# A change to a kernel

A Trainium2 kernel in raw Bass. Each change is traced through the code before it is run; then its result is given, and at the end why.

## The inputs

From the reference program:

~~~python
D_MODEL = 1024
BATCH = 1
SEQ = 256
DEPTH = 1
GRID_W = 64
CTX_LEN = 256
HEAD_DIM = 128
N_Q_HEADS = 8
N_KV_HEADS = 2
Q_PER_KV = N_Q_HEADS // N_KV_HEADS
Q_BLOCK = 128
ROPE_THETA = 10000.0
GLA_HEADS = 4
GLA_DK = D_MODEL // (2 * GLA_HEADS)
GLA_DV = D_MODEL // GLA_HEADS
GLA_GATE_RANK = 16
GLA_GATE_NORM = 16.0
GLA_CHUNK = 64
D_FF = 4 * D_MODEL
EPS = 1e-6
IN_SIZES = (
    N_KV_HEADS * HEAD_DIM,
    N_KV_HEADS * HEAD_DIM,
    GLA_HEADS * GLA_DK,
    GLA_HEADS * GLA_DV,
    GLA_GATE_RANK,
    GLA_GATE_RANK,
    N_Q_HEADS * HEAD_DIM,
    GLA_HEADS * GLA_DK,
    GLA_HEADS * GLA_DV,
    D_MODEL,
    D_MODEL,
)
N_CTX_GROUPS = 6
D_IN = int(sum(IN_SIZES))
IN_OFFSETS = tuple(int(o) for o in np.cumsum(IN_SIZES)[:-1])
CTX_COLS = int(sum(IN_SIZES[:N_CTX_GROUPS]))
N_MIXERS = 2
MLSTM_HEADS = 4
MLSTM_DK = 128
MLSTM_DV = D_MODEL // MLSTM_HEADS
MLSTM_CHUNK = 128
QK_WIDTH = MLSTM_HEADS * MLSTM_DK
V_WIDTH = MLSTM_HEADS * MLSTM_DV
PLE_DIM = 256
def setup_inputs(seed=0):
    out = dict(first_inputs(seed))
    for name, value in second_inputs(seed + 1).items():
        if name != "x":
            out[name + "_2"] = value
    return out
def setup_inputs(seed=0):
    import zlib
    import numpy as np
    out = dict(_drawn_inputs(seed))
    spreads = {}
    factors = {'norm1': 8.0,
     'q_norm': 39.29,
     'k_norm': 37.984,
     'b_gk_fwd': 8.0,
     'w_gk_bwd': 2.804,
     'b_gk_bwd': 8.0,
     'gla_norm': 22.524,
     'norm2': 17.589,
     'norm_ple_2': 200.0,
     'ple_gate_b_2': 200.0,
     'norm_mix_2': 44.96,
     'norm_mlp_2': 8.0,
     'mlstm_head_norm_2': 64.0,
     'p_2': 8.0,
     'mlstm_b_gates_2': 4.643,
     'ple_w_2': 8.0,
     'ple_gate_w_2': 8.0}
    for name, (base, spread) in spreads.items():
        noise = np.random.default_rng([zlib.crc32(name.encode()), seed]).standard_normal(out[name].shape)
        drawn = base * np.exp(spread * noise) if base else spread * noise
        out[name] = jnp.asarray(drawn.astype(out[name].dtype))
    for name, factor in factors.items():
        out[name] = (out[name] * factor).astype(out[name].dtype)
    return out
~~~

## The kernel

This version passes the check below. Parts that the changes do not touch are left out, as marked.

~~~python
from contextlib import ExitStack
import concourse.bass as bass
from concourse import mybir
import numpy as np
F32 = mybir.dt.float32
F32R = mybir.dt.float32r
U8 = mybir.dt.uint8
I32 = mybir.dt.int32
NO_SIGN = 0x7FFFFFFF
ALU = mybir.AluOpType
ACT = mybir.ActivationFunctionType
AX = mybir.AxisListType.X
P = 128
D = 1024
KC = D // P
T = 256
TT = T // P
NC = 512
RAW = 4
EPS = 1e-6
HD = 128
QH, KVH = 8, 2
GH = 4
DV = 256
RANK = 16
QK_SCALE = float(HD) ** -0.5
GATE_NORM = 16.0
FF_STEPS = 8
LEVELS = [128, 64, 32, 16, 8, 4, 2, 1]
LOWEST = -87.0
# ... lines 31 to 37 stand in the diff
FOUR_TILES = ("gv0", "gv1", "kv")
FEATURE_MAJOR = ("gq", "mq", "mk")
# ... lines 40 to 47 left out
SPLIT = MIXER1 + mlp_tiles("a") + MIXER2 + mlp_tiles("b") + TAIL
# ... lines 49 to 56 stand in the diff
    if n == "lr":
        return [("lr", 0)]
    if n == "gk":
        return [("b", 0), ("b", 1), ("a", 2), ("a", 3)]
    if n in FOUR_TILES:
        return [("a", t) for t in range(4)]
    if n in FEATURE_MAJOR:
        return [("b", 0), ("b", 1)]
    if n == "pw":
        return [("p", (t, j)) for j in range(2) for t in range(2)]
    return [("a", 0), ("a", 1)]
N_ATT = QH * TT
N_LVL = len(LEVELS)
PER_HEAD = N_LVL + 1
N_ITEMS = GH * PER_HEAD
# ... lines 72 to 77 stand in the diff
        self.steps, self.sums = steps, []
# ... lines 79 to 82 left out
    def group(self, n, g):
        return [("mm", n, g, q) for q in range(pieces(n, g))]
    def woven(self, n, side=(), ada=None):
        parts = [(g, q) for g in range(len(group_kinds(n))) for q in range(pieces(n, g))]
        rounds, cuts, sums = (((0, 3, 6, 9), (1, 4, 7, 10), ()) if len(parts) == 16 else
                              ((0, 2, 3, 5), (1, 3, 4, 6), ()) if ada is None else
                              ((0, 1, 2, 3), (1, 2, 3, 4), (4, 5, 6, 7)))
        after = SPLIT[SPLIT_AT[n] + 1]
# ... lines 91 to 157 left out
    return out + [m(GH - 1, 3), m(GH - 1, 4)]
# ... lines 159 to 179 stand in the diff
    a, b, c = (round(parts * i) for i in (2, 4, 6))
    p.woven("kv", lv[:a])
# ... lines 182 to 196 left out
    p.sums = []
# ... lines 198 to 206 left out
    last = lambda j, t: ("last", "a", j, t)
# ... lines 208 to 225 left out
    half = lambda i: [("round", e, i), ("cut", e, i)]
# ... lines 227 to 236 left out
    cuts = lambda n, js: [(kind, n, j) for j in js for kind in ("round", "cut")]
# ... lines 238 to 246 left out
PLAN1, PLAN2, PLAN3 = mixer1_plan(), mixer2_plan(), tail_plan()
# ... lines 248 to 256 left out
CUTS1 = [("pw", s[1]) if s[0] == "pcut" else (s[1] if s[0] == "cut" else f"ada{s[1]}", s[2])
         for s in PLAN1 if s[0] in ("cut", "ada", "pcut")]
CUTS = list(CUTS1)
# ... lines 260 to 265 stand in the diff
TURN_AT = {n: i for i, n in enumerate(TURNS)}
SHIFTED = ("n0", "n1", "n2")
# ... lines 268 to 275 stand in the diff
HEADS_OF = {x: [f"{x}{h}" for h in range(GH)] for x in ("gla", "mix")}
STAT_AT = {n: i for i, n in enumerate(["n0", "n1", "k", "q"] + HEADS_OF["gla"] + ["n2", "n3", "mix0", "mix1"]
# ... lines 278 to 282 left out
RES_AT = {"n2": 0, "n3": 4, "n4": 8, "n5": 12, "out": 16}
PIECES = [(t, j) for j in range(2) for t in range(TT)]
OUT_PIECES = [(t, j) for t in range(TT) for j in range(2)]
OUT_HALVES = [(0, NC)], [(0, NC)], [(0, NC)], [(0, NC // 2), (NC // 2, NC)]
QK_BLOCKS = (tuple(zip(range(4), (7, 6, 4, 5))), ((4, 7), (5, 6)))
# ... lines 288 to 294 stand in the diff
            return ctx.enter_context(nc.sbuf_tensor(name, shape, dt))
        def sem(name):
            return ctx.enter_context(nc.semaphore(name))
        raw = sb("raw", [P, RAW, 2, NC])
        w_hi = sb("w_hi", [P, 2, 8, NC], F32R)
        w_lo = sb("w_lo", [P, 2, 8, NC], F32R)
        act_hi = sb("act_hi", [P, KC, 2 * T], F32R)
        act_lo = sb("act_lo", [P, KC, 2 * T], F32R)
# ... lines 303 to 307 left out
        res = sb("res", [P, TT, D])
        arena = sb("arena", [P, 16, 1024])
        rows = sb("rows", [P, 2, D])
        cols = sb("cols", [P, N_COLS])
        mods = sb("mods", [P, 48, 2])
        gains = sb("gains", [P, 3, KC])
        rope = sb("rope", [P, TT, 2, HD])
        consts = sb("consts", [P, 6, P])
        lvl_mask = sb("lvl_mask", [P, N_LVL - 1, P], U8)
        stat = sb("stat", [P, 8, 16])
        mg = sb("mg", [P, 10, 16])
        gate_row = sb("gate_row", [P, 16])
# ... lines 320 to 326 stand in the diff
        def slots(first, n=1):
            return arena[:, first:first + n, :].rearrange("p s n -> p (s n)")
        def tiles2(first):
            return slots(first, 2).rearrange("p (t n) -> p t n", t=2)
        x_norm, x_norm2 = tiles2(14), tiles2(2)
        ctx_in = tiles2(10)
        junk = slots(9)
        gv = arena[:, 0:4, :]
        ada_row = slots(2, 2)
# ... lines 336 to 338 left out
        kv = slots(7, 2).rearrange("p (t n) -> p t n", t=4)
# ... lines 340 to 394 left out
        turn_y = slots(12, 2).rearrange("p (b k t) -> p b k t", b=4, t=P)
# ... lines 396 to 399 left out
        def crossed(d, m, w):
# ... lines 401 to 409 stand in the diff
                return mo[:, :, j * NC:(j + 1) * NC]
# ... lines 411 to 423 left out
        raw_in = [sem(f"raw_in{i}") for i in range(RAW)]
        ada_in = [sem(f"ada_in{p}") for p in range(EARLY_UNITS)]
        strips_done = sem("strips_done")
        unit_cut = sem("unit_cut")
# ... lines 428 to 434 stand in the diff
        small_hi_done, small_lo_done = sem("small_hi_done"), sem("small_lo_done")
# ... lines 436 to 438 left out
        silu_sig, silu_ready, mods_ready = sem("silu_sig"), sem("silu_ready"), sem("mods_ready")
        row_out, row_turned = sem("row_out"), sem("row_turned")
        ada_sum_done = sem("ada_sum_done")
        gain_ready = sem("gain_ready")
        sq_act, var_ready, guess_ready = sem("sq_act"), sem("var_ready"), sem("guess_ready")
        norm_ready = sem("norm_ready")
        turned, turn_y_dve, turn_y_act, turn_hi, turn_done = (
            sem("turned"), sem("turn_y_dve"), sem("turn_y_act"), sem("turn_hi"), sem("turn_done"))
# ... lines 447 to 479 left out
        def wait_cut(eng, u):
            eng.wait_ge(unit_cut, u + 1)
# ... lines 482 to 484 left out
        def gain_shift(name):
            return {"n0": (gains[:, 0], mods[:, 0:KC, 0]), "n1": (gains[:, 1], mods[:, 0:KC, 1]),
                    "n2": (gains[:, 2], mods[:, 24:32, 0])}[name]
        def wait_landed(eng, round_, slot):
            eng.wait_ge(raw_in[slot], 16 * round_ + 16)
        def wait_used(eng, n):
            if n[1] == "u":
                eng.wait_ge(hid_done, UP0[n[0]] + 2 * int(n[2:]) + 2)
            elif n[1] == "d":
                eng.wait_ge(down_done, (FF_STEPS - 1) * "ab".index(n[0]) + int(n[2:]) + 1)
            else:
                last = len(group_kinds(n)) - 1
                eng.wait_ge(group_done, GROUP_AT[n, last] + 1)
# ... lines 498 to 515 stand in the diff
                    wait_cut(sp, RAW * i + (first - RAW + s))
                    sp.dma_start(raw[:, s], stream[RAW * i + (first + s)]).then_inc(raw_in[s], 16)
            for u in range(first + rounds * RAW, N_UNITS):
                wait_cut(sp, u - RAW)
                sp.dma_start(raw[:, u % RAW], stream[u]).then_inc(raw_in[u % RAW], 16)
# ... lines 521 to 523 left out
            sp.wait_ge(stored, 32 * TT)
        @block.gpsimd
        def _(pool):
            def cuts(tiles):
                for n in tiles:
                    if CUTS[UNIT_AT[n] - 1][0] not in POOL_CUTS:
# ... lines 530 to 536 stand in the diff
            pool.wait_ge(strips_done, EARLY_UNITS)
            pool.dma_start(consts[:, 1:6], a["consts"][:, 1:6]).then_inc(params_in, 16)
# ... lines 539 to 564 left out
        def _(pe):
# ... lines 566 to 586 left out
            def mm(n, g, q):
# ... lines 588 to 590 left out
                if n in ("pg0", "pg1") and q == 0:
                    pe.wait_ge(res_ready, RES_AT["n5"] + 1 + PIECES.index((i % 4 // 2, i % 2)))
# ... lines 593 to 600 stand in the diff
                    if n == "wba0":
                        pe.wait_ge(ot_lo, QH)
                    if n in ("lr", "pw"):
                        pe.wait_ge(small_lo_done, 2 if n == "lr" else 3)
                base = T if n in RIGHT_HALF else 0
# ... lines 606 to 613 stand in the diff
                    if tile in GT_TILES:
                        last = ada_fin(o, tile)
                    else:
                        pe.wait_ge(ada_sum_done, ADA_ORDER.index(tile) + 1)
# ... lines 618 to 643 left out
                elif kind == "a":
                    for k in (2 * q, 2 * q + 1):
                        if g == 0 and k % 2 == 0:
                            wait_chunks(k)
                        if n == "wo0" and k % 4 == 0:
# ... lines 649 to 666 stand in the diff
                    for k in range(4 * (q % 2), 4 * (q % 2) + 4):
# ... lines 668 to 673 left out
            def turn(name, quarters=range(4)):
                i = TURN_AT[name]
                source = res if name in SCALED_LATER else x_norm2 if name == "n2" else x_norm
                if name == "n3" and quarters[0] == 0:
                    pe.wait_ge(relu_done, UP0["b"])
                for b in quarters:
                    t, half = b % TT, b // TT
                    keep_awake(psum[3 if name == "n1" else 7], AWAKE.get((name, b), 0))
                    if name in SCALED_LATER:
                        pe.wait_ge(res_ready, RES_AT[name] + b + 1)
                        if name == "n4":
# ... lines 685 to 691 stand in the diff
                        last = pe.transpose(psum[4 + b][:, k * P:(k + 1) * P], source[:, t, c:c + P], ident)
                    last.then_inc(turned, 1)
                keep_awake(psum[3 if name == "n1" else 0], AWAKE.get((name, "end", quarters[-1]), 0))
# ... lines 695 to 962 left out
            def m_head(part, h):
# ... lines 964 to 983 left out
                elif part == "c":
# ... lines 985 to 1000 left out
                    for (d, t), parts in terms.items():
                        if t == 0:
                            continue
                        for n, (j, c) in enumerate(parts):
# ... lines 1005 to 1050 stand in the diff
                elif kind == "qkturn":
                    qk_turn(step[1])
# ... lines 1053 to 1073 left out
        def _(act):
            chained = [0]
            def chain(ins):
                chained[0] += 1
                ins.then_inc(act_chain, 1)
                act.wait_ge(act_chain, chained[0])
            def exp_ln_set():
                act.preload_act_table_set("natural_log_exp_and_others")
            def hi_part(o, i):
                return act.activation(o, i, ACT.Copy)
            def split_unit(n, j):
                t, u = SPLIT_AT[n], UNIT[n, j]
                if t >= 2 and SPLIT[t - 2][1:] == "d7":
                    if j % 2 == 0:
                        act.wait_ge(acc_done, 4 * "ab".index(SPLIT[t - 2][0]) + 2 + j)
                elif j == 0 and t >= 2:
                    wait_used(act, SPLIT[t - 2])
                wait_landed(act, u // RAW, u % RAW)
                hi_part(w_hi[:, t % 2, 2 * j:2 * j + 2], raw[:, u % RAW]).then_inc(hi_done, 1)
# ... lines 1093 to 1095 left out
            def evac(n, g):
# ... lines 1097 to 1149 left out
                act.activation(o, i, ACT.Copy, scale=scale).then_inc(evac_act, 1)
            def square_sum(name, source):
# ... lines 1152 to 1158 stand in the diff
                                         ACT.Square, accum_out=stat[:, 4, 2 * t + j:2 * t + j + 1])
# ... lines 1160 to 1184 left out
            def turn(name, quarters=range(4)):
                i, y = TURN_AT[name], turn_y
                half = T if name == "n1" else 0
                for b in quarters:
                    if name in SHIFTED and b % 2 == 0:
                        gain, shift = gain_shift(name)
# ... lines 1191 to 1197 stand in the diff
                                                 scale=gain[:, at:at + 1], bias=shift[:, at:at + 1])
                        ins.then_inc(turn_y_act, 1)
                    wait_block(act, name, b)
                    c = half + (b % TT) * P
                    hi_part(act_hi[:, 4 * (b // TT):4 * (b // TT) + 4, c:c + P], y[:, b]).then_inc(turn_hi, 1)
# ... lines 1203 to 1352 left out
            def m_gates(part):
# ... lines 1354 to 1359 left out
                elif part == 3:
                    act.wait_ge(mg_max, 1)
                    hi_part(mg_cut[0], mg_t[:, 1, :].rearrange("p (d t) -> p d t", d=2)).then_inc(mg_hi, 1)
                    act.wait_ge(mg_md, 1)
                    act.activation(mg[:, 9, :], mg[:, 8, :], ACT.Exp, scale=-1.0).then_inc(mg_em, 1)
            def m_head(part, h):
                if part == "a":
# ... lines 1367 to 1376 stand in the diff
                    evac(step[1], step[2])
# ... lines 1378 to 1387 stand in the diff
                    act.wait_ge(cc_in, 16)
# ... lines 1389 to 1397 stand in the diff
                    hi_part(mg_w[:, :, 0:16], small[:, 256:384].rearrange("p (k n) -> p k n", k=KC)).then_inc(small_hi_done, 1)
                    hi_part(pick_r[0:GH, :], ident[0:GH, 0:GH]).then_inc(pick_ready, 1)
                elif kind == "pload":
                    act.wait_ge(p_loaded, 16)
                    act.wait_ge(small_lo_done, 2)
                    hi_part(small_hi[:, 0:512], p_in).then_inc(small_hi_done, 1)
# ... lines 1404 to 1472 left out
        def _(dve):
            chained = [0]
            def chain(ins):
                chained[0] += 1
                ins.then_inc(dve_chain, 1)
                dve.wait_ge(dve_chain, chained[0])
            def lo_part(o, x, hi):
                return dve.tensor_tensor(o, x, hi.bitcast(F32), ALU.subtract)
            def split_unit(n, j):
                t, u = SPLIT_AT[n], UNIT[n, j]
                s = slice(2 * j, 2 * j + 2)
                if n in POOL_CUTS:
# ... lines 1485 to 1491 stand in the diff
                    split_unit(n, j)
            def ada(tile, j):
# ... lines 1494 to 1533 left out
            def norm_sums(name, source):
                dve.wait_ge(sq_act, SQ_AT[name] + 1)
                pairs = stat[:, 4, 0:4].rearrange("p (t j) -> p t j", t=TT)
                chain(dve.tensor_tensor(stat[:, 4, 0:TT], pairs[:, :, 0], pairs[:, :, 1], ALU.add))
                rstd(name, TT, D)
# ... lines 1539 to 1545 stand in the diff
                if name == "n2":
# ... lines 1547 to 1556 left out
            def turn(name, quarters=range(4)):
                i, y = TURN_AT[name], turn_y
                half = T if name == "n1" else 0
                if name in SHIFTED:
                    gain, shift = gain_shift(name)
                else:
                    at = {"n3": C_MIX, "n4": C_MLP, "n5": C_PLE}[name]
                    gain = cols[:, at:at + KC]
                def lo(b):
                    dve.wait_ge(turn_hi, BLOCK_AT[name, b] + 1)
                    c = half + (b % TT) * P
                    s = slice(4 * (b // TT), 4 * (b // TT) + 4)
                    lo_part(act_lo[:, s, c:c + P], y[:, b], act_hi[:, s, c:c + P]).then_inc(turn_done, 1)
                for b in quarters:
                    if name in SHIFTED and b % 2 == 1:
                        continue
                    dve.wait_ge(turned, 4 * i + b + 1)
                    if name == "n1":
                        dve.wait_ge(turn_done, BLOCK_AT["n0", b] + 1)
                    if name in SHIFTED:
                        for k in range(4):
                            at = 4 * (b // TT) + k
                            ins = dve.tensor_scalar(y[:, b, k], psum[4 + b][:, k * P:(k + 1) * P], gain[:, at:at + 1],
                                                    shift[:, at:at + 1], ALU.mult, ALU.add)
                    else:
                        s = slice(4 * (b // TT), 4 * (b // TT) + 4)
# ... lines 1583 to 1590 stand in the diff
                    if name in SHIFTED:
                        if b > quarters[0]:
                            lo(b - 2)
                            lo(b - 1)
                    elif b > quarters[0]:
                        lo(b - 1)
                if name in SHIFTED:
                    lo(quarters[-1] - 1)
                lo(quarters[-1])
# ... lines 1600 to 1828 left out
            def merge(name, h, part):
# ... lines 1830 to 1856 left out
                elif part == 5:
                    dve.wait_ge(head_hi, n + 1)
                    turned_ = lambda v: v[:, 2 * h:2 * h + 2, T:2 * T].rearrange("p k (t i) -> p t k i", t=TT)
                    lo_part(turned_(act_lo), x.rearrange("p t (k i) -> p t k i", k=2),
                            turned_(act_hi)).then_inc(head_lo, 1)
            def cut_step(tag, up_, i):
# ... lines 1863 to 1869 stand in the diff
                for g in range(2):
                    dve.wait_ge(relu_done, 2 * i + (UP0[tag] + g + 1))
                    dve.tensor_tensor(hid_h[:, g], hid_r[:, g], hid_r[:, g], ALU.mult).then_inc(hsq_done, 1)
                for g in range(2):
# ... lines 1874 to 1876 left out
                    lo_part(act_lo[:, s, T:2 * T], hid_h[:, g].rearrange("p (b t) -> p b t", b=2),
                            act_hi[:, s, T:2 * T]).then_inc(hlo_done, 1)
            def mlp(tag, name):
# ... lines 1880 to 1886 stand in the diff
                    turn(name, (2, 3))
# ... lines 1888 to 2021 left out
            for step in PLAN1 + [("mlp", "a")] + PLAN2 + [("mlp", "b")] + PLAN3:
# ... lines 2023 to 2035 stand in the diff
                elif kind == "early":
                    chain(dve.memset(silu_m[:, :, :], 0.0))
                    dve.wait_ge(silu_sig, 1)
                    dve.tensor_tensor(silu_m[:, :, 0:2], silu_c[:, :, :], silu_e[:, :, :], ALU.mult).then_inc(silu_ready, 1)
                    dve.wait_ge(silu_ready, 1)
                    dve.tensor_copy(silu_c[:, :, :], silu_m[:, :, 0:2])
                elif kind == "prepare":
# ... lines 2043 to 2047 left out
                    dve.tensor_tensor(pick[0:32, :], ident[0:32, 0:16], ident[0:32, 16:32], ALU.add).then_inc(pick_ready, 1)
                    dve.wait_ge(small_lo_done, 2)
# ... lines 2050 to 2070 stand in the diff
                elif kind == "pcut":
# ... lines 2072 to 2122 left out
def shape_constants():
    i, j = np.arange(P)[:, None], np.arange(P)[None, :]
    consts = np.stack([i == j, i < j, i > j, i <= j, i >= j, i >= 0 * j], 1).astype(np.float32)
    masks = np.zeros((P, N_LVL - 1, P), np.float32)
# ... lines 2127 to 2129 left out
    grid, half = 64, HD // 2
    freqs = (10000.0 ** (-np.arange(0, half, 2, dtype=np.float32) / half)).astype(np.float32)
    tok = np.arange(T)
    ang = np.stack([x.astype(np.float32)[:, None] * freqs for x in (tok // grid, tok % grid)], 1)
# ... lines 2134 to 2141 stand in the diff
    def tile(w, rows, columns):
# ... lines 2143 to 2154 left out
    parts = {}
    for n in [f"ada{i}" for i in range(12)] + SPLIT + ["pw"]:
# ... lines 2157 to 2160 left out
        elif n in single:
            parts[n] = tile(single[n][0], 0, single[n][1])
        elif stem in down:
            parts[n] = down_tile(down[stem], NC * int(n[len(stem):]))
# ... lines 2165 to 2171 stand in the diff
    cols = np.concatenate([columns(v) for v in (
# ... lines 2173 to 2175 left out
    lr = w_in[:, LR:LR + 2 * RANK].reshape(KC, P, 2 * RANK).transpose(1, 0, 2).reshape(P, -1)
# ... lines 2177 to 2198 left out
~~~

## The check

Each version is built for the chip and then run in the instruction-level simulator with its race detector on. The run must end, and the outputs must be finite and agree with the reference within bounds. A version can fail by a data race, a semaphore race, a deadlock, NaN or inf, wrong values, a read of memory that it has not written, or a refusal by the build. The simulator fills memory that was never written with NaN and refuses most reads of bytes that still belong to an earlier tile.

## Change 1, to the kernel above

~~~diff
--- before.py
+++ after.py
@@ -31,7 +31,7 @@
 AK, GK, GV, LR, AQ, GQ, GO, GA, GG = 0, 512, 1024, 2048, 2080, 3104, 3616, 4640, 5664
 C_N1, C_N2, C_MIX, C_MLP, C_PLE, C_GLA, C_HEAD, C_ADA = [KC * i for i in range(8)]
 N_COLS = C_ADA + 48
-MIXER1 = ["gk", "gq", "kv", "gv0", "gv1", "aq0", "aq1", "ga0", "go0", "go1", "ga1", "wba0", "wba1", "gg0", "gg1",
+MIXER1 = ["gq", "gk", "kv", "gv0", "gv1", "aq0", "aq1", "ga0", "go0", "go1", "ga1", "wba0", "wba1", "gg0", "gg1",
           "wbg0", "wbg1", "wo0", "wo1"]
 MIXER2 = ["mq", "mk", "mv0", "mo0", "mv1", "mo1", "wmo0", "wmo1"]
 TAIL = ["pg0", "pg1"]
@@ -49,8 +49,8 @@
 UNITS_OF = {n: 4 for n in SPLIT}
 SPLIT_AT = {n: i for i, n in enumerate(SPLIT)}
 SUNIT_AT = {n: sum(UNITS_OF[m] for m in SPLIT[:i]) for i, n in enumerate(SPLIT)}
-EARLY = (0, 2, 1, 3)
 EARLY_UNITS = 16
+RING = (1, 4, 5, 6, 7, 8, 0)
 def group_kinds(n):
     if n.startswith("ada"):
         return [("fin", 0)]
@@ -72,6 +72,8 @@
 LATER = ("evac", "round", "cut", "att", "level", "gate", "log_decay", "decay", "gout", "gevac", "merge", "gstate", "mhead",
          "mgates")
 def pieces(n, g):
+    if n in ("gk", "gq") and group_kinds(n)[g][0] == "b":
+        return 8
     return 4 if group_kinds(n)[g][0] in ("a", "b") else 1
 class Plan:
     def __init__(self, steps):
@@ -159,21 +161,29 @@
 def p_cuts(n):
     return [s for j in range(5) for s in (("round", n, j), ("cut", n, j - 1)) if 0 <= s[2] < 4]
 def mixer1_plan():
-    cuts = lambda n, js: [(kind, n, j) for j in js for kind in ("round", "cut")]
-    p = Plan([("early",), ("norm", "n0"), ("row", 0), ("row", 1), ("mods", 0), ("turn", "n0", (0, 1))] + cuts("gk", (0, 1))
-             + [("mm", "gk", 0, 0), ("row", 2), ("row", 3), ("round", "gk", 2), ("mm", "gk", 0, 1), ("mods", 1),
-                ("mm", "gk", 1, 0), ("mm", "gk", 1, 1), ("turn", "n0", (2, 3)), ("cut", "gk", 2), ("round", "gk", 3),
-                ("cut", "gk", 3), ("norm", "n1"), ("mm", "gk", 0, 2), ("mm", "gk", 0, 3),
-                ("evac", "gk", 0), ("mm", "gk", 1, 2)] + cuts("gq", (0, 1, 2, 3))
-             + [("turn", "n1", (0, 1)), ("mm", "gk", 1, 3), ("evac", "gk", 1), ("mm", "gq", 0, 0), ("mm", "gq", 0, 1),
-                ("turn", "n1", (2, 3)), ("mm", "gq", 0, 2), ("mm", "gq", 0, 3), ("evac", "gq", 0)])
-    p.steps += p.group("gk", 2) + [("evac", "gk", 2), ("prepare",), ("mm", "gk", 3, 0), ("ada", 6, 0), ("mm", "gk", 3, 1),
-                                   ("ada", 6, 1), ("mm", "gk", 3, 2), ("ada", 6, 2), ("mm", "gk", 3, 3), ("evac", "gk", 3),
-                                   ("ada", 6, 3)]
-    p.steps += [("mm", "lr", 0, 0), ("round", "kv", 0), ("cut", "kv", 0), ("evac", "lr", 0), ("round", "kv", 1),
-                ("cut", "kv", 1), ("mm", "gq", 1, 0), ("gate", 0), ("round", "kv", 2), ("mm", "gq", 1, 1), ("log_decay", 0),
-                ("cut", "kv", 2), ("round", "kv", 3), ("mm", "gq", 1, 2), ("cut", "kv", 3), ("mm", "gq", 1, 3),
-                ("evac", "gq", 1)]
+    strip = lambda *units: [("strip", u) for u in units]
+    mm = lambda n, g, q, b: [("mm", n, g, 2 * q + b)]
+    both = lambda n, g, q: mm(n, g, q, 0) + mm(n, g, q, 1)
+    cut = lambda n, j: [("round", n, j), ("cut", n, j)]
+    bring = lambda q: [("row", q), ("columns", q), ("mods", q)]
+    p = Plan([("early",), ("norm", "n0")] + strip(0, 1, 2, 3) + [("flip", 0)] + bring(0) + [("raise", 0)]
+             + cut("gk", 0) + [("lower", 0)] + cut("gq", 0)
+             + both("gk", 0, 0) + strip(4, 5) + [("flip", 1)] + both("gk", 1, 0) + strip(6, 7) + cut("gk", 1)
+             + [("row", 1)] + mm("gq", 0, 0, 0) + [("columns", 1), ("mods", 1), ("raise", 1), ("lower", 1)]
+             + mm("gq", 0, 0, 1) + both("gq", 1, 0) + cut("gq", 1))
+    p.steps += (both("gk", 0, 1) + strip(8, 9) + [("flip", 2)] + both("gk", 1, 1) + strip(10, 11) + cut("gk", 2)
+                + [("row", 2)] + mm("gq", 0, 1, 0) + [("columns", 2), ("mods", 2), ("raise", 2), ("lower", 2)]
+                + mm("gq", 0, 1, 1) + both("gq", 1, 1) + cut("gq", 2))
+    p.steps += (both("gk", 0, 2) + strip(12, 13) + [("flip", 3)] + both("gk", 1, 2) + strip(14) + cut("gk", 3)
+                + mm("gq", 0, 2, 0) + strip(15) + [("row", 3)] + mm("gq", 0, 2, 1)
+                + [("columns", 3), ("mods", 3), ("raise", 3), ("lower", 3)] + both("gq", 1, 2) + cut("gq", 3))
+    p.steps += ([("norm", "n1")] + both("gk", 0, 3) + [("evac", "gk", 0)] + both("gk", 1, 3) + [("evac", "gk", 1)]
+                + [("turn", "n1", (0, 1))] + both("gq", 0, 3) + [("evac", "gq", 0)] + [("turn", "n1", (2, 3))]
+                + both("gq", 1, 3) + [("evac", "gq", 1)])
+    p.steps += p.group("gk", 2) + [("evac", "gk", 2), ("prepare",), ("mm", "lr", 0, 0), ("evac", "lr", 0)] + cut("kv", 0)
+    for q, side in enumerate(([], [("gate", 0)], [], [("log_decay", 0)])):
+        p.steps += [("mm", "gk", 3, q)] + side + (cut("kv", q + 1) if q < 3 else [])
+    p.steps += [("evac", "gk", 3)] + [("ada", 6, j) for j in range(4)]
     p.sums = ["ada6"]
     lv, att = level_steps(), [("att", i) for i in range(N_ATT + 3)]
     parts = len(lv) / 7
@@ -260,6 +270,8 @@
 for _n in SPLIT[SPLIT_AT["au1"]:]:
     CUTS += [("ada11", j) for j in range(4) if _n == "ad7"] + [(_n, j) for j in range(UNITS_OF[_n])]
 UNIT = {u: i for i, u in enumerate(CUTS)}
+_first = [s[1:] for s in PLAN1 if s[0] == "round"][0:8]
+HI_AT = {(n, j): _first.index((n, j)) if n in ("gk", "gq") else SUNIT_AT[n] + j for n in SPLIT for j in range(UNITS_OF[n])}
 UNIT_AT = {n: UNIT[n, 0] for n, j in CUTS}
 N_UNITS = len(CUTS)
 TURNS = ["n0", "n1", "n2", "n3", "n4", "n5"]
@@ -268,8 +280,8 @@
 BLOCKS = [(n, b) for n in ("n0", "n1") for b in range(4)]
 BLOCKS += [(n, b) for n in TURNS[2:] for b in range(4)]
 BLOCK_AT = {k: i for i, k in enumerate(BLOCKS)}
-Y_AT, _y = {}, [0, 0]
-for _n, _b in BLOCKS:
+Y_AT, _y = {}, [4, 4]
+for _n, _b in BLOCKS[4:]:
     _e = 1 if _n in SHIFTED and _b % 2 else 0
     _y[_e] += 1
     Y_AT[_n, _b] = (_e, _y[_e])
@@ -288,7 +300,7 @@
 SCALED_LATER = ("n3", "n4", "n5")
 AWAKE = {}
 UP0 = {"a": 0, "b": 2 * FF_STEPS}
-N_FIRST, N_PARAMS = 3, 9
+N_FIRST, N_PARAMS = 2, 9
 def build(nc, a, out):
     with ExitStack() as ctx:
         def sb(name, shape, dt=F32):
@@ -320,7 +332,6 @@
         silu_c = sb("silu_c", [P, KC, 2])
         silu_e = sb("silu_e", [P, KC, 2])
         silu_m = small[:, 0:256].rearrange("p (k v) -> p k v", k=KC)
-        strips = sb("strips", [P, 2])
         psum = [ctx.enter_context(nc.psum_tensor(f"bank{i}", [P, NC], F32)) for i in range(8)]
         ident, u_strict, l_strict, u_incl, l_incl, ones = (consts[:, i, :] for i in range(6))
         tri_pair = consts[:, 3:5, :]
@@ -401,9 +412,7 @@
             step = T + w if m == 0 else w - T
             return bass.AP(d.tensor, d.offset + m * T, [d.ap[0], [2 * w, T // (2 * w)], [step, 2], [1, w]])
         def early_unit(p):
-            if p in (7, 8):
-                return raw[:, p - 5]
-            return slots((1, 4, 5, 6, 7, 8, 0)[p % 9]).rearrange("p (k n) -> p k n", k=2)
+            return slots(RING[p % len(RING)])
         def gate_of(n):
             j = int(n[2])
             if n[:2] == "mo":
@@ -428,7 +437,8 @@
         hi_done = sem("hi_done")
         masks_ready = sem("masks_ready")
         x_again = sem("x_again")
-        cc_in, x_in, ctx_loaded, first_in = (sem(n) for n in ("cc_in", "x_in", "ctx_loaded", "first_in"))
+        cc_in, first_in = sem("cc_in"), sem("first_in")
+        x_in, ctx_loaded = ([sem(f"{n}{t}") for t in range(TT)] for n in ("x_in", "ctx_loaded"))
         params_in, late_in, p_loaded = sem("params_in"), sem("late_in"), sem("p_loaded")
         pw_hi = sem("pw_hi")
         b_rows_in = sem("b_rows_in")
@@ -498,18 +508,36 @@
         @block.sync
         def _(sp):
             stream = a["stream"]
-            for p in range(EARLY_UNITS):
-                if p >= 9:
-                    sp.wait_ge(strips_done, p - 8)
+            tokens = lambda name: a[name].rearrange("a (t p) n -> p (a t) n", p=P)
+            def early(p):
+                if p >= len(RING):
+                    sp.wait_ge(strips_done, p - len(RING) + 1)
                 sp.dma_start(early_unit(p), a["early"][p]).then_inc(ada_in[p], 16)
-                if p == 7:
-                    for u in (0, 1):
-                        sp.dma_start(raw[:, u], stream[u]).then_inc(raw_in[u], 16)
-            for u in (2, 3):
-                sp.wait_ge(strips_done, u + 6)
-                sp.dma_start(raw[:, u], stream[u]).then_inc(raw_in[u], 16)
-            sp.dma_start(ctx_in, a["ctx"].rearrange("a (t p) n -> p (a t) n", p=P)).then_inc(ctx_loaded, 16)
-            first = RAW
+            def unit(u):
+                if u >= RAW:
+                    wait_cut(sp, u - RAW)
+                sp.dma_start(raw[:, u % RAW], stream[u]).then_inc(raw_in[u % RAW], 16)
+            for t in range(TT):
+                sp.dma_start(res[:, t, :], tokens("x")[:, t]).then_inc(x_in[t], 16)
+            for p in range(4):
+                early(p)
+            for u in range(3):
+                unit(u)
+            for p in range(4, 8):
+                early(p)
+            unit(3)
+            unit(4)
+            for p in range(8, 12):
+                early(p)
+            unit(5)
+            unit(6)
+            for p in range(12, 16):
+                early(p)
+                if p % 2 == 0:
+                    t = p // 2 % 2
+                    sp.dma_start(ctx_in[:, t, :], tokens("ctx")[:, t]).then_inc(ctx_loaded[t], 16)
+            unit(7)
+            first = 2 * RAW
             rounds = (N_UNITS - first) // RAW
             with sp.Fori(0, rounds) as i:
                 for s in range(RAW):
@@ -530,7 +558,7 @@
                         wait_cut(pool, UNIT_AT[n] - 1)
                     for j in range(UNITS_OF[n]):
                         u, at = UNIT_AT[n] + j, slice(2 * j, 2 * j + 2)
-                        pool.wait_ge(hi_done, SUNIT_AT[n] + j + 1)
+                        pool.wait_ge(hi_done, HI_AT[n, j] + 1)
                         pool.tensor_tensor(w_lo[:, SPLIT_AT[n] % 2, at], raw[:, u % RAW],
                                            w_hi[:, SPLIT_AT[n] % 2, at].bitcast(F32), ALU.subtract).then_inc(unit_cut, 1)
             wait_cut(pool, UNIT_AT["gk"] + 3)
@@ -593,8 +621,6 @@
                 elif q == 0 and i >= 4:
                     e, count = EVAC[ORDER[i - 4]]
                     pe.wait_ge(evac_act if e == "act" else evac_dve, count)
-                if (n, g, q) == ("gq", 0, 0):
-                    pe.wait_ge(mods_ready, 2)
                 if n == "gk" and g == 2 and q in (0, 2):
                     pe.wait_ge(turn_done, BLOCK_AT["n1", 1 + q] + 1)
                 if g == 0 and q == 0:
@@ -606,8 +632,10 @@
                 def wait_chunks(k):
                     if n in ("wbg0", "wmo0"):
                         pe.wait_ge(head_lo, k // 2 + (1 if n == "wbg0" else 1 + GH))
-                    if n in ("gk", "mq", "pg0") and k % 4 == 0:
-                        pe.wait_ge(turn_done, BLOCK_AT[{"gk": "n0", "mq": "n3", "pg0": "n5"}[n], 1 + k // 2] + 1)
+                    if n == "gk":
+                        pe.wait_ge(turn_done, BLOCK_AT["n0", k // 2] + 1)
+                    if n in ("mq", "pg0") and k % 4 == 0:
+                        pe.wait_ge(turn_done, BLOCK_AT[{"mq": "n3", "pg0": "n5"}[n], 1 + k // 2] + 1)
                     wait_cut(pe, UNIT[n, k // 2])
                 if kind == "fin":
                     tile = int(n[3:])
@@ -649,18 +677,15 @@
                             pe.wait_ge(y_lo, 2 * (k // 4) + which + 1)
                         last = product(o[:, :], chunk(n, k), acts(k), slice(base + which * P, base + which * P + P),
                                        slice(0, NC), k == 0, k == KC - 1)
-                elif n in ("gk", "mq"):
-                    turns = [(q % 2, k) for k in range(4 * (q // 2), 4 * (q // 2) + 4)]
-                    if (n, g) == ("gk", 0) and q >= 2:
-                        turns = [(b, k) for b in range(2) for k in (2 * q, 2 * q + 1)]
-                    for b, k in turns:
+                elif n in ("gk", "gq", "mq"):
+                    pairs = pieces(n, g) // 2
+                    b = q % 2
+                    for k in range(KC // pairs * (q // 2), KC // pairs * (q // 2 + 1)):
                         c = (2 * which + b) * P
                         if g == 0 and b == 0 and k % 2 == 0:
                             wait_chunks(k)
                         last = product(o[:, b * T:(b + 1) * T], chunk(n, k), acts(k), slice(base, base + T),
                                        slice(c, c + P), k == 0 and b == 0, k == KC - 1, feature_major=True, shared=True)
-                        if (n, g, q, k) == ("gk", 0, 1, 1):
-                            columns(3)
                 else:
                     b = q // 2
                     c = (2 * which + b) * P
@@ -685,7 +710,14 @@
                             pe.wait_ge(head_y, 2 * GH)
                     elif b < TT or name == "n2":
                         pe.wait_ge(norm_ready, TT * i + b + 1)
-                    if i > 0:
+                    if name == "n1":
+                        if b < 2:
+                            pe.wait_ge(turn_y_act if b else turn_y_dve, 4)
+                        elif b == 2:
+                            pe.wait_ge(row_out, 4)
+                        else:
+                            pe.wait_ge(mods_ready, 4)
+                    else:
                         wait_block(pe, TURNS[i - 1], b)
                     for k in range(4):
                         c = (4 * half + k) * P
@@ -1005,46 +1037,48 @@
                             last = pe.matmul(psum[4][:, d * P:(d + 1) * P], m_s[:, j, c:c + P], mv[:, j, h, 0:P],
                                              start=(n == 0), stop=(n == len(parts) - 1))
                     last.then_inc(mh_num, 1)
-            def columns(pos):
-                tile = EARLY[pos]
-                pe.wait_ge(row_out, pos + 1)
+            def strip(p):
+                part, unit = p % 4, early_unit(p).rearrange("p (k n) -> p k n", k=4)
+                half = slice(T * (part % 2), T * (part % 2) + T)
+                if p == 0:
+                    pe.wait_ge(silu_ready, 1)
+                if part == 0 and p > 0:
+                    pe.wait_ge(row_out, p // 4)
+                pe.wait_ge(ada_in[p], 16)
+                for k in range(4):
+                    last = pe.matmul(psum[6][32 * k:32 * k + 32, half], silu_m[:, 4 * (part // 2) + k, :], unit[:, k, :],
+                                     start=(part == 0), stop=(part >= 2), skip_group_check=True)
+                last.then_inc(strips_done, 1)
+            def flip(q):
+                if q == 0:
+                    pe.wait_ge(first_in, 16 * N_FIRST)
+                    pe.wait_ge(norm_ready, TT)
+                for c in range(2):
+                    if q > 0:
+                        pe.wait_ge(turn_y_act if c else turn_y_dve, q)
+                    for t in range(TT):
+                        last = pe.transpose(psum[4 + c][:, t * P:(t + 1) * P], x_norm[:, t, (2 * q + c) * P:(2 * q + c + 1) * P],
+                                            ident)
+                last.then_inc(turned, 1)
+            def columns(q):
+                pe.wait_ge(row_out, q + 1)
+                if q > 0:
+                    pe.wait_ge(mods_ready, q)
                 for b in range(4):
-                    c = 4 * tile + b
-                    last = pe.matmul(psum[2 * (pos // 2)][:, 2 * c:2 * c + 2], ada_row[:, c * P:(c + 1) * P], strips[:, :],
-                                     start=True, stop=True)
-                if pos % 2 == 1:
-                    last.then_inc(row_turned, 1)
-            def early():
-                pe.wait_ge(silu_ready, 1)
-                for p in range(EARLY_UNITS):
-                    pos, part = p // 4, p % 4
-                    pe.wait_ge(ada_in[p], 16)
-                    for k in range(2):
-                        strip = 32 * (2 * (part % 2) + k)
-                        last = pe.matmul(psum[pos][strip:strip + 32, :], silu_m[:, 2 * part + k, :],
-                                         early_unit(p)[:, k, :], start=(part < 2), stop=(part >= 2))
-                    last.then_inc(strips_done, 1)
-                    if p == 6:
-                        pe.wait_ge(first_in, 16 * N_FIRST)
-                        columns(0)
-                    if p == 7:
-                        turn("n0", (0, 1))
-                        columns(1)
-                        turn("n0", (2, 3))
-                    if p == 12:
-                        columns(2)
-                    if p == 13:
-                        pe.wait_ge(mods_ready, 1)
-                        mm("gk", 0, 0)
+                    c = q * NC + b * P
+                    last = pe.transpose(psum[7][:, b * P:(b + 1) * P], ada_row[:, c:c + P], ident)
+                last.then_inc(row_turned, 1)
             for step in PLAN1 + [("mlp", "a")] + PLAN2 + [("mlp", "b")] + PLAN3:
                 kind = step[0]
-                if kind == "mm" and step[1:] != ("gk", 0, 0):
+                if kind == "mm":
                     mm(*step[1:])
-                elif kind == "early":
-                    early()
+                elif kind == "strip":
+                    strip(step[1])
+                elif kind == "flip":
+                    flip(step[1])
                 elif kind == "columns":
                     columns(step[1])
-                elif kind == "turn" and step[1] != "n0":
+                elif kind == "turn":
                     turn(*step[1:])
                 elif kind == "last":
                     last_down(*step[1:])
@@ -1152,7 +1186,9 @@
                 i = SQ_AT[name]
                 if i > 0:
                     act.wait_ge(var_ready, STAT_AT[name])
-                for n, (t, j) in enumerate(PIECES):
+                for n, (t, j) in enumerate(PIECES if name in RES_AT else OUT_PIECES):
+                    if name not in RES_AT:
+                        act.wait_ge((ctx_loaded if name == "n1" else x_in)[t], 16)
                     if name in RES_AT:
                         act.wait_ge(res_ready, RES_AT[name] + n + 1)
                     ins = act.activation(junk[:, n % 2 * NC:(n % 2 + 1) * NC], source[:, t, j * NC:(j + 1) * NC],
@@ -1191,7 +1227,7 @@
                         act.wait_ge(turned, 4 * i + b + 2)
                         if name == "n1":
                             act.wait_ge(turn_done, BLOCK_AT["n0", b + 1] + 1)
-                        act.wait_ge(gain_ready, {"n0": 1, "n1": 2, "n2": 5}[name] + (b if name != "n2" else 0))
+                        act.wait_ge(gain_ready, {"n1": 8, "n2": 9}[name])
                         for k in range(4):
                             at = 4 * (b // TT) + k
                             ins = act.activation(y[:, b + 1, k], psum[5 + b][:, k * P:(k + 1) * P], ACT.Identity,
@@ -1367,10 +1403,8 @@
                     act.wait_ge(mh_arg, h + 1)
                     act.activation(m_d, m_d, ACT.Exp, scale=-1.0).then_inc(mh_exp, 1)
             act.dma_start(silu_c[:, :, :], a["cc"]).then_inc(cc_in, 16)
-            act.dma_start(res[:, :, :], a["x"].rearrange("a (t p) n -> p (a t) n", p=P)).then_inc(x_in, 16)
             act.dma_start(consts[:, 0], a["consts"][:, 0]).then_inc(first_in, 16)
             act.dma_start(cols[:, :], a["cols"]).then_inc(first_in, 16)
-            act.dma_start(strips[:, :], a["strips"]).then_inc(first_in, 16)
             for step in PLAN1 + [("mlp", "a")] + PLAN2 + [("mlp", "b")] + PLAN3:
                 kind = step[0]
                 if kind == "evac":
@@ -1378,10 +1412,6 @@
                 elif kind == "round":
                     split_unit(step[1], step[2])
                 elif kind == "norm":
-                    if step[1] == "n0":
-                        act.wait_ge(x_in, 16)
-                    if step[1] == "n1":
-                        act.wait_ge(ctx_loaded, 16)
                     square_sum(step[1], ctx_in if step[1] == "n1" else res)
                     guess(step[1], TT)
                 elif kind == "early":
@@ -1389,9 +1419,20 @@
                     act.activation(silu_e[:, :, :], silu_c[:, :, :], ACT.Sigmoid).then_inc(silu_sig, 1)
                     exp_ln_set()
                 elif kind == "row":
-                    pos, tile = step[1], EARLY[step[1]]
-                    act.wait_ge(strips_done, 4 * pos + 4)
-                    act.activation(ada_row[:, tile * NC:(tile + 1) * NC], psum[pos][:, :], ACT.Copy).then_inc(row_out, 1)
+                    q = step[1]
+                    act.wait_ge(strips_done, 4 * q + 4)
+                    act.activation(ada_row[:, q * NC:(q + 1) * NC], psum[6][:, :], ACT.Copy).then_inc(row_out, 1)
+                elif kind == "raise":
+                    q = step[1]
+                    gain, shift = gain_shift("n0")
+                    act.wait_ge(turned, q + 1)
+                    act.wait_ge(gain_ready, 2 * q + 1)
+                    act.activation(turn_y[:, q].rearrange("p k t -> p (k t)")[:, T:2 * T], psum[5][:, 0:T],
+                                   ACT.Identity, scale=gain[:, 2 * q + 1:2 * q + 2],
+                                   bias=shift[:, 2 * q + 1:2 * q + 2]).then_inc(turn_y_act, 1)
+                    act.wait_ge(turn_y_act, q + 1)
+                    act.wait_ge(turn_y_dve, q + 1)
+                    hi_part(act_hi[:, 2 * q:2 * q + 2, 0:T], turn_y[:, q].rearrange("p (c h) t -> p c (h t)", c=2)).then_inc(turn_hi, 1)
                 elif kind == "prepare":
                     act.wait_ge(params_in, 16 * N_PARAMS)
                     hi_part(lr_w[:, :, 0:32], small[:, 0:256].rearrange("p (k n) -> p k n", k=KC)).then_inc(small_hi_done, 1)
@@ -1485,7 +1526,7 @@
                     return
                 if CUTS[u - 1][0] in POOL_CUTS:
                     wait_cut(dve, u - 1)
-                dve.wait_ge(hi_done, SUNIT_AT[n] + j + 1)
+                dve.wait_ge(hi_done, HI_AT[n, j] + 1)
                 lo_part(w_lo[:, t % 2, s], raw[:, u % RAW], w_hi[:, t % 2, s]).then_inc(unit_cut, 1)
             def split(n):
                 for j in range(UNITS_OF[n]):
@@ -1539,7 +1580,8 @@
             def norm(name, source):
                 if name == "n1":
                     dve.wait_ge(turned, 4)
-                    dve.wait_ge(ctx_loaded, 16)
+                    for t in range(TT):
+                        dve.wait_ge(ctx_loaded[t], 16)
                 norm_sums(name, source)
                 if name in SCALED_LATER:
                     return
@@ -1583,8 +1625,6 @@
                         src = psum[4 + b][:, :].rearrange("p (k t) -> p k t", k=4)
                         ins = dve.tensor_tensor(y[:, b], src, gain[:, s].unsqueeze(2).broadcast_to([P, 4, P]), ALU.mult)
                     ins.then_inc(turn_y_dve, 1)
-                    if name == "n0" and b == 2:
-                        split_unit("gk", 2)
                     if name == "n2" and b == 0:
                         norm_quarter(2)
                         norm_quarter(3)
@@ -1863,7 +1903,7 @@
                 n = tag + ("u2" if up_ else "d1")
                 for j in range(4):
                     s = slice(2 * j, 2 * j + 2)
-                    dve.wait_ge(hi_done, 8 * i + (SUNIT_AT[n] + j + 1))
+                    dve.wait_ge(hi_done, 8 * i + (HI_AT[n, j] + 1))
                     lo_part(w_lo[:, SPLIT_AT[n] % 2, s], raw[:, UNIT[n, j] % RAW],
                             w_hi[:, SPLIT_AT[n] % 2, s]).then_inc(unit_cut, 1)
             def hidden(tag, i, c):
@@ -1880,7 +1920,7 @@
                 if tag == "a":
                     dve.scalar_tensor_tensor(out=gains[:, 2], in0=mods[:, 32:40, 0], scalar=1.0,
                                              in1=cols[:, C_N2:C_N2 + KC], op0=ALU.add, op1=ALU.mult).then_inc(gain_ready, 1)
-                    dve.wait_ge(gain_ready, 5)
+                    dve.wait_ge(gain_ready, 9)
                 if name in SCALED_LATER:
                     split_unit("bu0", 2)
                     split_unit("bu0", 3)
@@ -2023,13 +2063,14 @@
                 kind = step[0]
                 if kind == "evac":
                     evac(step[1], step[2])
-                elif kind == "cut" and step[1:] != ("gk", 2):
+                elif kind == "cut":
                     split_unit(step[1], step[2])
                 elif kind == "ada":
                     ada(step[1], step[2])
                 elif kind == "norm":
                     if step[1] == "n0":
-                        dve.wait_ge(x_in, 16)
+                        for t in range(TT):
+                            dve.wait_ge(x_in[t], 16)
                     norm(step[1], ctx_in if step[1] == "n1" else res)
                     if step[1] == "n3":
                         mixer_scales()
@@ -2050,21 +2091,34 @@
                     dve.wait_ge(params_in, 16 * N_PARAMS)
                     dve.tensor_copy(lvl_mask[:, :, :], mask_in).then_inc(masks_ready, 1)
                 elif kind == "mods":
-                    half = step[1]
-                    at = slice(4 * half, 4 * half + 4)
-                    if half == 0:
+                    q = step[1]
+                    at = slice(2 * q, 2 * q + 2)
+                    if q == 0:
                         dve.wait_ge(first_in, 16 * N_FIRST)
-                    dve.wait_ge(row_turned, half + 1)
+                    dve.wait_ge(row_turned, q + 1)
+                    sums = stat[:, 7, 8:16].rearrange("p (a c v) -> p a c v", a=2, c=2)
+                    chain(dve.tensor_reduce(stat[:, 7, 8:16].rearrange("p (b v) -> p b v", b=4),
+                                            psum[7][:, :].rearrange("p (b s r) -> p b r s", b=4, s=4)[:, :, 0:2, :], AX, ALU.add))
                     bias = cols[:, C_ADA:C_ADA + 16].rearrange("p (a c) -> p a c", a=2)[:, :, at]
-                    sums = psum[2 * half][:, 0:32].rearrange("p (a c v) -> p a c v", a=2, v=2)[:, :, at, :]
                     dve.tensor_tensor(mods[:, 0:16, :].rearrange("p (a c) v -> p a c v", a=2)[:, :, at, :], sums,
-                                      bias.unsqueeze(3).broadcast_to([P, 2, 4, 2]), ALU.add).then_inc(mods_ready, 1)
-                    dve.wait_ge(mods_ready, half + 1)
+                                      bias.unsqueeze(3).broadcast_to([P, 2, 2, 2]), ALU.add).then_inc(mods_ready, 1)
+                    dve.wait_ge(mods_ready, q + 1)
                     for v in range(2):
-                        dve.scalar_tensor_tensor(out=gains[:, v, at], in0=mods[:, KC + 4 * half:KC + 4 * half + 4, v],
-                                                 scalar=1.0, in1=cols[:, C_N1 + 4 * half:C_N1 + 4 * half + 4],
+                        dve.scalar_tensor_tensor(out=gains[:, v, at], in0=mods[:, KC + 2 * q:KC + 2 * q + 2, v],
+                                                 scalar=1.0, in1=cols[:, C_N1 + 2 * q:C_N1 + 2 * q + 2],
                                                  op0=ALU.add, op1=ALU.mult).then_inc(gain_ready, 1)
-                    dve.wait_ge(gain_ready, 2 * half + 2)
+                    dve.wait_ge(gain_ready, 2 * q + 2)
+                elif kind == "raise":
+                    q = step[1]
+                    gain, shift = gain_shift("n0")
+                    dve.wait_ge(turned, q + 1)
+                    dve.tensor_scalar(turn_y[:, q].rearrange("p k t -> p (k t)")[:, 0:T], psum[4][:, 0:T],
+                                      gain[:, 2 * q:2 * q + 1], shift[:, 2 * q:2 * q + 1], ALU.mult, ALU.add).then_inc(turn_y_dve, 1)
+                elif kind == "lower":
+                    q = step[1]
+                    dve.wait_ge(turn_hi, q + 1)
+                    lo_part(act_lo[:, 2 * q:2 * q + 2, 0:T], turn_y[:, q].rearrange("p (c h) t -> p c (h t)", c=2),
+                            act_hi[:, 2 * q:2 * q + 2, 0:T]).then_inc(turn_done, 1)
                 elif kind == "pload":
                     dve.wait_ge(small_hi_done, 3)
                     lo_part(small_lo[:, 0:512], p_in, small_hi[:, 0:512]).then_inc(small_lo_done, 1)
@@ -2134,8 +2188,7 @@
     cos, sin = np.cos(ang).astype(np.float32), np.sin(ang).astype(np.float32)
     rope = np.stack([np.stack([cos, cos], 2).reshape(T, HD), np.stack([-sin, sin], 2).reshape(T, HD)], 1)
     rope = rope.reshape(TT, P, 2, HD).transpose(1, 0, 2, 3)
-    strips = (np.arange(P)[:, None] % 32 == np.arange(2)[None, :]).astype(np.float32)
-    return {"consts": consts, "strips": strips, "lvl_mask": masks, "rope": np.ascontiguousarray(rope),
+    return {"consts": consts, "lvl_mask": masks, "rope": np.ascontiguousarray(rope),
             "ones_row": np.ones((1, 512), np.float32)}
 def laid_out(inp):
     w_in, m_in = inp["w_in"][0], inp["mlstm_w_in_2"][0]
@@ -2165,7 +2218,12 @@
         else:
             parts[n] = tile(several[stem][0], 0, several[stem][1] + NC * int(n[len(stem):]))
     units = [parts[n][j] for n, j in CUTS]
-    early = [parts[f"ada{i}"][j] for i in EARLY for j in range(4)]
+    early = []
+    for q in range(4):
+        for rows in (0, NC):
+            for c in (T * q, D + T * q):
+                w = inp["w_ada"][0][rows:rows + NC, c:c + T].reshape(4, P, T).transpose(1, 0, 2)
+                early.append(w.reshape(P, 4 * T))
     def columns(v):
         return v.reshape(-1, P).T
     gla_norm = np.tile(inp["gla_norm"][0], GH)
~~~

### Trace

1. Hunks in order.
- `MIXER1` swaps `gq` and `gk`, so the `w_hi`/`w_lo` parity is gq 0, gk 1.
- `RING` has seven arena slots; `EARLY` is gone.
- `pieces` gives 8 for the feature-major groups of gk and gq.
- `mixer1_plan` is rewritten with `strip`, `flip`, `row`, `columns`, `mods`, `raise` and `lower` per quarter q.
- `HI_AT` replaces `SUNIT_AT` in `hi_done` waits. `Y_AT` starts at 4, 4.
- `N_FIRST` is 2, `strips` is removed, and `x_in`/`ctx_loaded` become lists.
- SP issues x, early units, stream units 0 to 7 and ctx explicitly.
- PE: strips use bank 6, flips banks 4 and 5, columns bank 7.
- ACT and DVE: the matching steps; `gain_ready` totals move to 8 and 9.
- Host: early units are repacked as [P, 4*256], without `strips`.

2. Do the strips compute the right thing? Host order per q is rows 0 shift, rows 0 scale, rows 512 shift, rows 512 scale. In `strip`, `part % 2` picks the column half and `4 * (part // 2) + k` the row chunk, so the two agree. Part 0 has `start=True` in each of four quadrants over columns 0:256. Part 1 has `start=False` on columns 256:512. Per the Trainium skill's PSUM page, `first_mm` clears the bits of the whole 2 KiB bank on the quadrants written, and a later matmul without it overwrites where the bit is clear. Part 1 therefore overwrites, while parts 2 and 3 accumulate. For q=1, part 0 waits `row_out >= 1`, so ACT has finished reading bank 6. All 128 partitions and 512 columns are written before `row` reads them at `strips_done >= 4q+4`.

3. Ring reuse. p=7 reuses slot 1 of p=0 and waits `strips_done >= 1`; p=12 reuses arena slot 8 of p=5 and waits 6; p=15 uses slot 1 again (p=8) and waits 9. Slots 2, 3 (`ada_row`), 9 (`junk`), 10, 11 (ctx), 12, 13 (`turn_y`) and 14, 15 (`x_norm`) are not in `RING`. This closes with `strips_done, p - len(RING) + 1`.

4. Could SP block the machine? CUTS begins gk0, gq0, gk1, gq1, gk2, gq2, gk3, gq3, kv0. Units 0 to 2 go out unblocked. Unit 3 follows early(7), which needs strip 0. Unit 4 waits `unit_cut >= 1`, and gk0's cut needs, of the strips, flips and units, only strips 0 to 3, flip 0 and unit 0. early(8) to early(11) need at most strip 4. Unit 5 needs cut 1 and unit 6 needs cut 2 (gk1), which the plan puts before strip 8. early(12) is then free, early(15) needs strip 8, and unit 7 needs cut 3. ctx goes out at p=12 (t=0) and p=14 (t=1). The loop starts at `first = 8`, its first wait being cut 4. Every such wait points to an earlier plan step, so no cycle is visible.

5. Quarter chain. `flip(q)` writes bank 4 after `turn_y_dve >= q` and bank 5 after `turn_y_act >= q`, both from `raise`. x_norm is covered by `norm_ready >= 2` and the identity by `first_in >= 32`; two DMAs increment `first_in`, matching `N_FIRST = 2`. `columns(q)` waits `row_out >= q+1` and `mods_ready >= q`, so bank 7 has been read. The reduction views bank 7 as (b s r), keeps r 0:2 and sums s, giving (b v) = (a c v) for shift/scale and two chunks. The bias slice `[:, :, 2q:2q+2]` and the mods slice match. `chain` orders the reduction before the add, and `mods_ready` orders the add before the gains.

6. Raise and lower. DVE writes `turn_y[:, q]` flat 0:256 (chunk 2q), ACT 256:512 (chunk 2q+1). ACT waits `gain_ready >= 2q+1`, the v=0 gain of quarter q; `mods` was finished before it. DVE itself waited 2q+2. ACT then waits both y semaphores before `hi_part`, and DVE waits `turn_hi >= q+1` before the subtraction. The (c h) t view gives [P, 2, 256], the same shape as `act_hi[:, 2q:2q+2, 0:T]`. Both token tiles lie side by side as in the old layout.

7. Counts carried to n1. After four quarters `turned`, `turn_hi`, `turn_done`, `turn_y_dve` and `turn_y_act` are all 4. For n1, `turned` waits begin at 5, `BLOCK_AT` begins at 4, and `Y_AT["n1", 0]` is 5 from `{}, [4, 4]`. PE's n1 transposes wait per bank: bank 4 `turn_y_dve >= 4`, bank 5 `turn_y_act >= 4`, bank 6 `row_out >= 4`, bank 7 `mods_ready >= 4`. `norm` of n1 waits `turned >= 4` before overwriting x_norm. ACT waits `gain_ready` 8, and 9 for n2, which equals eight gains plus one. All agree.

8. Cut counts. The rounds are interleaved, so hi_done for gq1 is index 3, and `HI_AT` returns 3 where `SUNIT_AT` would give 1. For kv, 8+j is right since eight units precede. Pool's `u = UNIT_AT[n] + j` assumes contiguous units, which is false for gk and gq. The contents of `POOL_CUTS` are not printed; its removed special case `split_unit("gk", 2)` puts gk on DVE, but gq cannot be confirmed.

9. Weight buffers. kv (index 2) waits `wait_used("gq")`, whose last group is gq1, completed before the kv round. gv0 waits for gk's group 3, whose matmuls the plan puts before the woven kv. So is gk overwritten before gk2 and gk3 read it? No: kv takes parity 0 and gk is parity 1.

10. Matmul pieces. For gk/gq `pairs` is 4, so q=0,1 take k 0,1 for b=0,1 and q=6,7 take k 6,7. For mq `pairs` is 2, k ranges of four, as before. `start` holds only for k=0, b=0; b=1 finds its bits cleared. gk's wait at k is `turn_done >= k//2 + 1` plus the unit cut, so q=2 (k=2) waits lower 1 and unit_cut 3. gq g=0 waits its own cuts and runs behind gk on PE; k 2,3 come after gk's. The line that increments `group_done` is left out; whether it uses `pieces` is not visible. Groups start and finish in the order gk0, gk1, gq0, gq1, gk2, lr, gk3; the first four need no evacuation wait, and banks 4 to 7 are apart from them if groups rotate over four banks.

11. Moved work. gq1's evacuation is now before `prepare`, and gq0's before n1's last two transposes. A destination in slots 14 or 15 would collide, but that line is left out. `gate 0` and `log_decay 0` come right after lr's evacuation, still after `prepare`, and after gk2, which waits for all n1 turns, so banks 4 to 7 are drained. `small` is loaded only after `strips_done >= 16`, so `silu_m` is no longer read. `stat[:, 7, 8:16]` is new scratch; its other users are not printed, and the n0 norm precedes it on DVE.

12. Loads. ACT and DVE wait `x_in[t]` and `ctx_loaded[t]`, each one DMA of 16. `square_sum` in t-major order writes `2 * t + j` columns unchanged. Operands are legal: the transposes are 128x128, outputs start at 0/32/64/96, and DVE reads one PSUM input.

13. No fault follows from the printed lines. The riskiest new access is bank 6, reused by strips, row and the n1 transpose, closed by `pe.wait_ge(row_out, p // 4)` and `pe.wait_ge(row_out, 4)`. The residual risk is in unprinted lines: evacuation destinations, the `stat` scratch and `POOL_CUTS`. The forecast is a pass.

Verdict before the run: it passes the check (chance of passing: 77 in 100).

### Result

The version passed the check.

## Why change 1 passed

A near version failed with a data race:

~~~text
PsumBankConflict: PSUM bank conflict (core 0): DVE READ(bank4) and the earlier Activation READ(bank4) both use PSUM bank 4, partitions 0-31, and nothing orders them: the earlier instruction is Activation instruction #12 and engine DVE is only synchronized with Activation instructions through #11.
Prior Instruction I-4613 : ACT Activation wait:S[gain_ready]>=1 out=[dt.float32@arena_set+12544:[[16384, 128], [1, 256]]] in=[dt.float32@bank4_set+256:[[512, 128], [1, 256]], dt.float32@mods_set+2:[[96, 128], [2, 1]], dt.float32@gains_set+1:[[24, 128], [1, 1]], 0] func=ActivationFunctionType.Identity  update:S[turn_y_act]++1
[cut]
~~~

From that version to this one:

~~~diff
--- before.py
+++ after.py
@@ -713,6 +713,5 @@
                     if name == "n1":
                         if b < 2:
-                            pe.wait_ge(turn_y_dve, b + 3)
-                            pe.wait_ge(turn_y_act, b + 3)
+                            pe.wait_ge(turn_y_act if b else turn_y_dve, 4)
                         elif b == 2:
                             pe.wait_ge(row_out, 4)
@@ -1055,11 +1054,9 @@
                     pe.wait_ge(first_in, 16 * N_FIRST)
                     pe.wait_ge(norm_ready, TT)
-                if q >= 2:
-                    pe.wait_ge(turn_y_dve, q - 1)
-                    pe.wait_ge(turn_y_act, q - 1)
                 for c in range(2):
+                    if q > 0:
+                        pe.wait_ge(turn_y_act if c else turn_y_dve, q)
                     for t in range(TT):
-                        at = c * T + t * P
-                        last = pe.transpose(psum[4 + q % 2][:, at:at + P], x_norm[:, t, (2 * q + c) * P:(2 * q + c + 1) * P],
+                        last = pe.transpose(psum[4 + c][:, t * P:(t + 1) * P], x_norm[:, t, (2 * q + c) * P:(2 * q + c + 1) * P],
                                             ident)
                 last.then_inc(turned, 1)
@@ -1431,5 +1428,5 @@
                     act.wait_ge(turned, q + 1)
                     act.wait_ge(gain_ready, 2 * q + 1)
-                    act.activation(turn_y[:, q].rearrange("p k t -> p (k t)")[:, T:2 * T], psum[4 + q % 2][:, T:2 * T],
+                    act.activation(turn_y[:, q].rearrange("p k t -> p (k t)")[:, T:2 * T], psum[5][:, 0:T],
                                    ACT.Identity, scale=gain[:, 2 * q + 1:2 * q + 2],
                                    bias=shift[:, 2 * q + 1:2 * q + 2]).then_inc(turn_y_act, 1)
@@ -2116,5 +2113,5 @@
                     gain, shift = gain_shift("n0")
                     dve.wait_ge(turned, q + 1)
-                    dve.tensor_scalar(turn_y[:, q].rearrange("p k t -> p (k t)")[:, 0:T], psum[4 + q % 2][:, 0:T],
+                    dve.tensor_scalar(turn_y[:, q].rearrange("p k t -> p (k t)")[:, 0:T], psum[4][:, 0:T],
                                       gain[:, 2 * q:2 * q + 1], shift[:, 2 * q:2 * q + 1], ALU.mult, ALU.add).then_inc(turn_y_dve, 1)
                 elif kind == "lower":
~~~

The riskiest place is `raise`, where DVE and ACT both read the transposed quarter after the same `turned` wait, with nothing between them. Here `flip` writes chunk c to `psum[4 + c]`. DVE reads only `psum[4][:, 0:T]` and ACT only `psum[5][:, 0:T]`, so they need no mutual order. PE rewrites a bank only after its own reader: `turn_y_act if c else turn_y_dve` reaching q, or 4 for n1.

The near version put both chunks in `psum[4 + q % 2]`. DVE read columns 0:T and ACT `T:2 * T` of one bank. The message names the ACT read I-4613 at bank4 offset 256, waiting `gain_ready` >= 1, so q = 0. The DVE read is not named by id; it is likely the `tensor_scalar` of `raise` 0. DVE was synchronized only through Activation instruction #11, and the ACT read is #12. Disjoint columns do not help.

The deciding rule stands in the message, and the Trainium skill's PSUM page agrees: two engines on one bank and quadrant collide, read against read included. That the near version could raise `PSUM_COLLISION` on a chip, if the two reads fall at the same time, follows from that page; not run.

The trace in hindsight. The forecast was right. Steps 1 and 5 decided it by placing flips in banks 4 and 5 with a wait per reader; the unordered DVE and ACT reads were never posed as a risk, and step 13 ranked bank 6 first.
False words:
- Step 3, "p=15 uses slot 1 again": `RING[15 % 7]` is arena slot 4, shared with p=8; the wait of 9 is right.
- Step 8, "its removed special case": `split_unit("gk", 2)` stood in DVE's `turn`, not in Pool's code.
- Step 11, "come right after lr's evacuation": `("gate", 0)` follows gk3's piece 1 and `("log_decay", 0)` its piece 3.

Steps 8, 10 and 11 leaned on left-out lines. The pass settles, for the simulator, the doubts on `POOL_CUTS`, evacuation destinations and the `stat` scratch.

To carry over. When a change lets two engines read one transposed result after the same semaphore, check that each reads its own PSUM bank or quadrant, or that a wait orders them, since disjoint columns and read-only access do not help; then check that the writer waits for each bank's own reader.
